# A change to a kernel

A Trainium2 kernel in raw Bass. Each change is traced through the code before it is run; then its result is given, and at the end why.

## The inputs

From the reference program:

~~~python
D_MODEL = 1024
BATCH = 1
SEQ = 256
DEPTH = 1
CHUNK = 64
Q_BLOCK = 128
DSA_HEADS = 8
DSA_HEAD_DIM = D_MODEL // DSA_HEADS
IDX_HEADS = 8
IDX_DIM = 64
IDX_TOPK_MAX = 256
GLA_HEADS = 4
GLA_DK = D_MODEL // 2 // GLA_HEADS
GLA_DV = D_MODEL // GLA_HEADS
GATE_RANK = 16
GATE_TAU = 16.0
N_EXPERTS = 32
TOP_K = 4
D_FF = D_MODEL
SWIGLU_LIMIT = 7.0
SWIGLU_ALPHA = 1.702
EXPERT_BLOCK = 128
EPS = 1e-6
IN_SIZES = (DSA_HEADS * DSA_HEAD_DIM, DSA_HEADS * DSA_HEAD_DIM, DSA_HEADS * DSA_HEAD_DIM,
            IDX_HEADS * IDX_DIM, IDX_DIM, IDX_HEADS,
            GLA_HEADS * GLA_DK, GLA_HEADS * GLA_DK, GLA_HEADS * GLA_DV, GLA_HEADS * GLA_DV,
            GATE_RANK, D_MODEL, D_MODEL)
IN_WIDTH = sum(IN_SIZES)
kernel_name = 'hybrid_dsa_gla_moe_adaln_block'
_drawn_inputs = setup_inputs
def setup_inputs(seed: int = 0) -> dict:
    key = jax.random.key(seed)
    ks = jax.random.split(key, 24)
    D = D_MODEL
    def nrm(k, shape, scale):
        return jax.random.normal(k, shape, jnp.float32) * scale
    return {
        'x': nrm(ks[0], (BATCH, SEQ, D), 1.0),
        'c': nrm(ks[1], (BATCH, D), 1.0),
        'w_ada': nrm(ks[2], (DEPTH, D, 6 * D), D ** -0.5),
        'b_ada': nrm(ks[3], (DEPTH, 6 * D), 0.02),
        'norm1_g': 1.0 + nrm(ks[4], (DEPTH, D), 0.02),
        'w_in': nrm(ks[5], (DEPTH, D, IN_WIDTH), D ** -0.5),
        'w_gate_lr': nrm(ks[6], (DEPTH, GATE_RANK, GLA_HEADS * GLA_DK), GATE_RANK ** -0.5),
        'b_gate': nrm(ks[7], (DEPTH, GLA_HEADS * GLA_DK), 0.1),
        'gla_norm_g': 1.0 + nrm(ks[8], (DEPTH, GLA_DV), 0.02),
        'w_branch_a': nrm(ks[9], (DEPTH, DSA_HEADS * DSA_HEAD_DIM, D), (DSA_HEADS * DSA_HEAD_DIM) ** -0.5),
        'w_branch_b': nrm(ks[10], (DEPTH, GLA_HEADS * GLA_DV, D), (GLA_HEADS * GLA_DV) ** -0.5),
        'w_out': nrm(ks[11], (DEPTH, D, D), D ** -0.5),
        'norm2_g': 1.0 + nrm(ks[12], (DEPTH, D), 0.02),
        'router_w': nrm(ks[13], (DEPTH, D, N_EXPERTS), D ** -0.5),
        'router_b': nrm(ks[14], (DEPTH, N_EXPERTS), 0.01),
        'w_gate_up': nrm(ks[15], (DEPTH, N_EXPERTS, D, 2 * D_FF), D ** -0.5),
        'b_gate_up': nrm(ks[16], (DEPTH, N_EXPERTS, 2 * D_FF), 0.02),
        'w_down': nrm(ks[17], (DEPTH, N_EXPERTS, D_FF, D), D_FF ** -0.5),
        'b_down': nrm(ks[18], (DEPTH, N_EXPERTS, D), 0.02),
        'final_g': 1.0 + nrm(ks[19], (D,), 0.02),
    }
def setup_inputs(seed=0):
    import zlib
    import numpy as np
    out = dict(_drawn_inputs(seed))
    spreads = {}
    factors = {'gla_norm_g': 3.889,
     'b_gate_up': 6.732,
     'b_down': 8.0,
     'final_g': 7.897,
     'router_b': 3.764}
    for name, (base, spread) in spreads.items():
        noise = np.random.default_rng([zlib.crc32(name.encode()), seed]).standard_normal(out[name].shape)
        drawn = base * np.exp(spread * noise) if base else spread * noise
        out[name] = __import__('jax').numpy.asarray(drawn.astype(out[name].dtype))
    for name, factor in factors.items():
        out[name] = (out[name] * factor).astype(out[name].dtype)
    return out
~~~

## The kernel

This version passes the check below. Parts that the changes do not touch are left out, as marked.

~~~python
import itertools
import math
from contextlib import ExitStack
import concourse.bass as bass
from concourse import mybir
F32 = mybir.dt.float32
I32 = mybir.dt.int32
BF16 = mybir.dt.bfloat16
ALU = mybir.AluOpType
ACT = mybir.ActivationFunctionType
AX = mybir.AxisListType
ds = bass.ds
P = 128
CHUNK = 64
EPS = 1e-6
IDX_DIM = 64
GATE_TAU = 16.0
TOP_K = 4
LIMIT = 7.0
ALPHA = 1.702
GATE_MOST = LIMIT / (1.0 + math.exp(-ALPHA * LIMIT))
HIDDEN = -1.0e30
GONE = -3.0e38
PAD = -2.0e38
SLOTS = 64
PLAN = (
# ... lines 27 to 44 left out
NUMBER = {name: n for n, (name, _) in enumerate(PLAN)}
TAKER = dict(PLAN)
FIRST = ["ada0", "ada1", "ada2", "colA", "xT0", "xT2", "ada3", "colB", "xT1", "xT3"]
TAKEN = [(name, TAKER[name]) for name in FIRST] + PLAN[10:]
OUT_COUNT = {name: 1 + sum(1 for _, w in TAKEN[:n] if w == who) for n, (name, who) in enumerate(TAKEN)}
PIECES = (
# ... lines 51 to 58 left out
PIECE_NO = {(kind, c): n for n, (kind, c, _) in enumerate(PIECES)}
def hybrid_block(nc, x, c, w_ada, b_ada, norm1_g, w_in, w_gate_lr, b_gate, gla_norm_g, w_branch_a, w_branch_b, w_out,
                 norm2_g, router_w, router_b, w_gate_up, b_gate_up, w_down, b_down, final_g, out):
    _, T, D = x.shape
    TT, KT = T // P, D // P
    H = D // P
    IH = 8
    GH = 4
    DV = D // GH
    NCH = T // CHUNK
    RANK = w_gate_lr.shape[1]
    E = w_gate_up.shape[1]
    MAXB = E + T * TOP_K // SLOTS
# ... lines 72 to 74 left out
    col, at = {}, 0
# ... lines 76 to 78 left out
    def columns(w, a, n):
        return w[0, :, a:a + n].rearrange("(k p) n -> p k n", p=P)
    def piece_source(kind, i):
        w = {"ada": w_ada, "wa": w_branch_a, "wb": w_branch_b, "wo": w_out}.get(kind, w_in)
        return columns(w, col.get(kind, 0) + 512 * i, 512)
    x2_store = nc.dram_tensor("x2_store", [T, D], F32, kind="Internal").ap()
    with ExitStack() as ctx:
        KB = 1024
        base = 16512
        def sb(name, at_kb, shape, dt=F32):
            return nc.alloc_sbuf_tensor_at(name, shape, dt, offset=base + int(at_kb * KB))
        def sem(name):
            return ctx.enter_context(nc.semaphore(name))
# ... lines 92 to 97 left out
        G = sb("G", 72, [P, GH * T])
        qe = sb("qe", 76, [P, GH, T])
        ke = sb("ke", 80, [P, GH, T])
        kd = sb("kd", 84, [P, GH, T])
        kdt = sb("kdt", 88, [P, TT, GH * P])
        S = [None, sb("S1", 72, [P, GH * DV]), sb("S2", 84, [P, GH * DV]), sb("S3", 92, [P, GH * DV])]
        z = sb("z", 84, [P, GH * T])
        wiT = sb("wiT", 88, [IH, T])
        softp = sb("softp", 88, [P, GH * T])
        reset = sb("reset", 92, [P, GH * T])
        AT = sb("AT", 96, [P, 512])
        qiT = sb("qiT", 98, [P, IH // 2, T])
# ... lines 110 to 114 left out
        qaT = sb("qaT", 120, [P, H, T])
        gaT = sb("gaT", 120, [P, KT, T])
        junk = sb("junk", 120, [P, D])
        kaT = sb("kaT", 128, [P, H, T])
        gmT = sb("gmT", 128, [P, KT, T])
        va = sb("va", 136, [P, TT, D])
        mergedT = sb("mergedT", 136, [P, KT, T])
        yb = sb("yb", 144, [P, TT, D])
        bgu = sb("bgu", 144, [3 * E, 2 * D])
        xn = sb("xn", 152, [P, TT, D])
        rel = [sb(f"rel{i}", 152 + 2 * i, [P, 512]) for i in range(2)]
        ojunk = sb("ojunk", 166, [P, DV])
        yaT = sb("yaT", 152, [P, H, T])
        ybT = sb("ybT", 160, [P, KT, T])
        h2T = sb("h2T", 160, [P, KT, T])
        wgl = sb("wgl", 160, [RANK, GH * P])
        wsm = sb("wsm", 162, [P, KT, P])
        lrT = sb("lrT", 167, [RANK, T])
        prob = [sb(f"prob{i}", 168 + 2 * i, [P, 512]) for i in range(4)]
        probT = [sb(f"probT{i}", 176 + 2 * i, [P, 512]) for i in range(4)]
        gt1 = sb("gt1", 168, [P, D])
        sc2g = sb("sc2g", 172, [P, D])
        sh2 = sb("sh2", 176, [P, D])
        gt2 = sb("gt2", 180, [P, D])
        score = [sb("score0", 184, [P, P]), sb("score1", 184.5, [P, T])]
        work = [[sb("work00", 185.5, [P, P]), sb("work01", 186, [P, P])],
                [sb("work10", 186.5, [P, T]), sb("work11", 187.5, [P, T])]]
        keep = [sb("keep0", 188.5, [P, P]), sb("keep1", 189, [P, T])]
        modq = [sb(f"modq{i}", 184 + 2 * i, [P, 512]) for i in range(2)]
        tmp = sb("tmp", 188, [P, 512])
        fgb = sb("fgb", 190, [P, D])
        ident = sb("ident", 194, [P, P])
        ones = sb("ones", 194.5, [P, P])
        inv32 = sb("inv32", 195, [P, P])
        stack = sb("stack", 197.0, [P, 32])
        before = sb("before", 195.5, [P, P])
        silc = sb("silc", 196, [P, KT, 32])
        gng = sb("gng", 200.75, [P, DV])
        wr = sb("wr", 201.75, [P, KT, E])
        rb = sb("rb", 202.75, [1, E])
        m_at = [203.0]
        def small(name, shape, dt=F32):
            n = 1
            for s in shape[1:]:
                n *= s
            t = sb(name, m_at[0], shape, dt)
            m_at[0] += (n * 4 + 31) // 32 * 32 / KB
            assert base + m_at[0] * KB <= 229368
            return t
        params = small("params", [P, 4 * KT + GH])
        ccol, bcol = params[:, 0:KT], params[:, KT:3 * KT]
        g1, bg = params[:, 3 * KT:4 * KT], params[:, 4 * KT:4 * KT + GH]
        csig = small("csig", [P, KT])
        gain1 = small("gain1", [P, KT])
        shift1 = small("shift1", [P, KT])
        wis = small("wis", [P, TT, IH])
        gsum = small("gsum", [P, GH, NCH])
        decay = small("decay", [P, GH, NCH])
        top8 = [small(f"top8_{i}", [P, 8]) for i in range(2)]
        mx = small("mx", [P, 24])
# ... lines 175 to 253 left out
        bank = [ctx.enter_context(nc.psum_tensor(f"bank{i}", [P, 512], F32)) for i in range(8)]
# ... lines 255 to 257 left out
        tile_full = sem("tile_full")
        out_act = sem("out_act")
        out_dve = sem("out_dve")
        piece_in = [sem(f"piece_in{i}") for i in range(NP2)]
        x_in, wsm_in, wgl_in, late_in = (sem(n) for n in ("x_in", "wsm_in", "wgl_in", "late_in"))
# ... lines 263 to 302 left out
        def tile(name):
            return bank[NUMBER[name] % 8]
        def wait_tile(eng, name):
            eng.wait_ge(tile_full, NUMBER[name] + 1)
        def wait_read(eng, name):
            if name.startswith("sum"):
                eng.wait_ge(modq_ready, int(name[3:]) + 1)
            else:
                wait_tile(eng, name)
        def wait_out(eng, name):
            eng.wait_ge(out_act if TAKER[name] == "A" else out_dve, OUT_COUNT[name])
        class Steps:
            def __init__(self, eng, own):
                self.eng, self.own, self.count, self.last = eng, own, {}, None
            def __call__(self, ins, signal=None):
                signal = signal or self.own
                ins.then_inc(signal, 1)
                self.count[signal.name] = self.count.get(signal.name, 0) + 1
                self.last = (signal, self.count[signal.name])
            def settle(self):
                self.eng.wait_ge(*self.last)
        block = ctx.enter_context(nc.Block())
        @block.sync
        def _(sp):
            def load_expert_piece(e, j):
                if j < 8:
                    w = w_gate_up[0, e, (j // 2) * 2 * P:(j // 2 + 1) * 2 * P, :].rearrange("(p r) n -> p r n", r=2)
                    sp.dma_start(gu_slot[j][:], w[:, j % 2, :]).then_inc(gu_in[j], 16)
                else:
                    i = j - 8
                    w = w_down[0, e, (i // 2) * 4 * P:(i // 2 + 1) * 4 * P, :].rearrange("(p r) n -> p r n", r=4)
                    sp.dma_start(dn_slot[i][:], w[:, 2 * (i % 2):2 * (i % 2) + 2, :]).then_inc(dn_in[i], 16)
            def land(e, n):
                w, rows, r = ((w_gate_up, slice(n * 2 * P, (n + 1) * 2 * P), 2) if n < 4 else
                              (w_down, slice((n - 4) * 4 * P, (n - 3) * 4 * P), 4))
                src = w[0, e, rows, :] if isinstance(e, int) else w[0, ds(e, 1), rows, :].rearrange("a p n -> (a p) n")
                sp.dma_start(landing[n % 3][:].rearrange("p a n -> p (a n)"),
                             src.rearrange("(p r) n -> p (r n)", r=r)).then_inc(unit_landed[n], 16)
            for n, (kind, i, last) in enumerate(PIECES):
                if n >= NP2:
                    wait_read(sp, PIECES[n - NP2][2])
                sp.dma_start(piece[n % NP2][:], piece_source(kind, i)).then_inc(piece_in[n % NP2], 16)
                if n == 3:
                    sp.dma_start(wsm[:, :, 0:96], columns(w_in, col["ki"], 96)).then_inc(wsm_in, 16)
                    sp.dma_start(wsm[:, :, 96:P], columns(w_in, col["lr"], 32)).then_inc(wsm_in, 16)
                if n == 4:
                    sp.dma_start(wgl[:], w_gate_lr[0]).then_inc(wgl_in, 16)
                if n == 7:
                    sp.dma_start(gng[:], gla_norm_g[0:1, :].to_broadcast([P, DV])).then_inc(late_in, 16)
                    sp.dma_start(wr[:], router_w[0].rearrange("(k p) n -> p k n", p=P)).then_inc(late_in, 16)
                    sp.dma_start(rb[:], router_b[0:1, :]).then_inc(late_in, 16)
                if kind in ("wa", "wb"):
                    wait_tile(sp, "o3")
                    load_expert_piece(0, 8 + 2 * (kind == "wb") + i)
            for j in range(8):
                user = [last for n, (_, _, last) in enumerate(PIECES) if n % NP2 == j // 2][-1]
                wait_read(sp, user)
                load_expert_piece(0, j)
            second_unit_in_place = [gu_in[1], gu_in[3], gu_in[5], gu_in[7], dn_in[1], dn_in[3]]
            for t in range(TT):
                sp.wait_ge(x2_ready, 2 * t + 2)
                sp.dma_start(x2_store[t * P:(t + 1) * P, :], xs[:, t, :]).then_inc(x2_kept, 16)
# ... lines 365 to 369 left out
            def expert_at(place):
                return sp.value_load(table_x[0:1, place:place + 1] if isinstance(place, int) else table_x[0:1, ds(place, 1)], min_val=0, max_val=E - 1)
            def land_rest(place):
                expert = expert_at(place)
                for n in range(3, 6):
                    sp.wait_ge(second_unit_in_place[n - 3], 16 * place + 16)
                    land(expert, n)
# ... lines 377 to 393 left out
            for t in range(TT):
                for q in range(2):
                    cols_ = slice(512 * q, 512 * q + 512)
                    sp.wait_ge(scaled_dve if t else scaled_act, q + 1)
                    sp.dma_start(out[0, t * P:(t + 1) * P, cols_], final[:, t, cols_]).then_inc(stored, 16)
# ... lines 399 to 481 left out
        def _(act):
            step = Steps(act, act_step)
            A = nc.scalar.activation
            act.dma_start(param_rows[0:KT, :], c[0].rearrange("(k p) -> k p", p=P)).then_inc(param_in, 16)
            act.dma_start(param_rows[KT:3 * KT, :], b_ada[0, 0:2 * D].rearrange("(k p) -> k p", p=P)).then_inc(param_in, 16)
            act.dma_start(param_rows[3 * KT:4 * KT, :], norm1_g[0].rearrange("(k p) -> k p", p=P)).then_inc(param_in, 16)
            act.dma_start(param_rows[4 * KT:4 * KT + GH, :], b_gate[0].rearrange("(h p) -> h p", p=P)).then_inc(param_in, 16)
            act.dma_start(xs[:], x[0].rearrange("(t p) n -> p t n", p=P)).then_inc(x_in, 16)
            def take(name, *ops):
                wait_tile(act, name)
                for n, (o, i, f, kw) in enumerate(ops):
                    ins = A(o, i, f, **kw)
                    if n == len(ops) - 1:
                        step(ins, out_act)
                    else:
                        step(ins)
            act.wait_ge(param_full, 1)
            step(A(params[:], bank[7][:, 0:4 * KT + GH], ACT.Copy), param_out)
            step.settle()
            step(A(csig[:], ccol, ACT.Sigmoid), csig_ready)
            act.wait_ge(x_in, 16)
            for t in range(TT):
                step(A(xn[:, t, :], xs[:, t, :], ACT.Square, accum_out=sq[:, t:t + 1]), xss_ready)
            act.wait_ge(xvar_ready, 1)
            step(A(root[:, 0:TT], sqe[:, 0:TT], ACT.Sqrt), xroot_ready)
            for i in range(4):
                take(f"ada{i}", (modp[i][:], tile(f"ada{i}")[:], ACT.Copy, {}))
            act.wait_ge(gain1_ready, 1)
            take("xT1", *[(hT[:, k, 0:P], tile("xT1")[:, (k % 4) * P:(k % 4 + 1) * P], ACT.Identity,
                           dict(scale=gain1[:, k:k + 1], bias=shift1[:, k:k + 1])) for k in range(4, 8)])
            take("small", (kiT[0:64, :], tile("small")[0:64, 0:T], ACT.Copy, {}),
                 (kiT[64:P, :], tile("small")[0:64, 0:T], ACT.Copy, {}),
                 (wiT[:], tile("small")[64:64 + IH, 0:T], ACT.Copy, dict(scale=float(IH) ** -0.5)),
                 (lrT[:], tile("small")[96:96 + RANK, 0:T], ACT.Copy, {}))
            for i in range(2):
                take(f"qi{i}", (qiT[:, 2 * i:2 * i + 2, :].rearrange("p a b -> p (a b)"), tile(f"qi{i}")[:], ACT.Copy,
                                dict(scale=IDX_DIM ** -0.5)))
            take("wi", (wis[:].rearrange("p t h -> p (t h)"), tile("wi")[:, 0:TT * IH], ACT.Copy, {}))
            for i in range(2):
                take(f"z{i}", *[(z[:, (2 * i + j) * T:(2 * i + j + 1) * T], tile(f"z{i}")[:, j * T:(j + 1) * T], ACT.Identity,
                                 dict(bias=bg[:, 2 * i + j:2 * i + j + 1])) for j in range(2)])
            step.settle()
            step(A(softp[:], z[:], ACT.Abs))
            step.settle()
            step(A(softp[:], softp[:], ACT.Exp, scale=-1.0))
            step.settle()
            step(A(softp[:], softp[:], ACT.Ln, bias=1.0), softp_ready)
            def take_qk(dst, kind, i):
                take(f"{kind}{i}", (dst[:, 2 * i:2 * i + 2, :].rearrange("p a b -> p (a b)"), tile(f"{kind}{i}")[:], ACT.Copy, {}))
            def take_rows(dst, kind, i):
                cc, t = divmod(i, TT)
                take(f"{kind}{i}", (dst[:, t, 512 * cc:512 * cc + 512], tile(f"{kind}{i}")[:], ACT.Copy, {}))
            take_qk(qaT, "qa", 0)
            take_qk(qaT, "qa", 1)
# ... lines 536 to 550 left out
            for t in range(TT):
                take(f"kdT{t}", (kdt[:, t, :], tile(f"kdT{t}")[:], ACT.Copy, {}))
            take("AT", (AT[:], tile("AT")[:], ACT.Copy, {}))
            take_qk(kaT, "ka", 2)
            take_qk(kaT, "ka", 3)
# ... lines 556 to 559 left out
            def exps(g):
                n, w = (4, P) if g < 2 else (2, 2 * P)
                act.wait_ge(nmx_ready, g + 1)
                for j in range(n):
                    ins = A(prob[g % 4][:, j * w:(j + 1) * w], prob[g % 4][:, j * w:(j + 1) * w], ACT.Exp,
                            bias=nmx[:, 4 * g + j:4 * g + j + 1], accum_out=esum[:, 4 * g + j:4 * g + j + 1])
                    step(ins, exp_ready if j == n - 1 else None)
            def gate_sig(i):
                cc, t = divmod(i, TT)
                wait_tile(act, f"gb{i}")
                step(A(yb[:, t, 512 * cc:512 * cc + 512], tile(f"gb{i}")[:], ACT.Sigmoid), gsig_ready)
            def take_probT(g):
                if g >= 4:
                    wait_tile(act, f"ya{g - 4}")
                take(f"pt{g}", (probT[g % 4][:], tile(f"pt{g}")[:], ACT.Copy, {}))
            def take_ya(i):
                t, half = divmod(i, 2)
                take(f"ya{i}", (yaT[:, 4 * half:4 * half + 4, t * P:(t + 1) * P],
                                tile(f"ya{i}")[:].rearrange("p (h q) -> p h q", h=4), ACT.Copy, {}))
# ... lines 579 to 604 left out
            def take_sig(dst, kind, i):
                take(f"{kind}{i}", (dst[:, 2 * i:2 * i + 2, :].rearrange("p a b -> p (a b)"), tile(f"{kind}{i}")[:], ACT.Sigmoid, {}))
            def take_T(dst, kind, i):
                t, half = divmod(i, 2)
                take(f"{kind}{i}", (dst[:, 4 * half:4 * half + 4, t * P:(t + 1) * P],
                                    tile(f"{kind}{i}")[:].rearrange("p (h q) -> p h q", h=4), ACT.Copy, {}))
# ... lines 611 to 621 left out
            def square_sum(t, cc):
                act.wait_ge(x2_ready, 2 * t + cc + 1)
                step.settle()
                step(A(junk[:, 0:512], xs[:, t, 512 * cc:512 * cc + 512], ACT.Square, accum_out=sq[:, 2 * cc + t:2 * cc + t + 1]),
                     x2ss_ready)
            def norm_root(t):
                act.wait_ge(x2var_ready, t + 1)
                step(A(root[:, t:t + 1], sqe[:, t:t + 1], ACT.Sqrt), x2root_ready)
            def take_partial(t):
                take(f"rp{t}", (rpart[:, t * P:(t + 1) * P], tile(f"rp{t}")[:, 0:P], ACT.Copy, {}))
# ... lines 632 to 657 left out
            act.wait_ge(wt_full, 1)
            A(wT[:], x_bank[:, 0:P], ACT.Copy).then_inc(wt_out, 1)
            act.wait_ge(tables_ready, 1)
            act.wait_ge(part_ready, 3 * TT)
            nb = act.value_load(table_n, min_val=E, max_val=MAXB)
            def act_block(g1_, g2_):
                act.wait_ge(gu_full, g1_)
                A(sig[:], gu_bank[0][:], ACT.Sigmoid, scale=ALPHA).then_inc(sig_ready, 1)
                if g2_ is not None:
                    act.wait_ge(gath_full, g2_)
                    A(gx[:], x_bank[:], ACT.Copy).then_inc(gx_out, 1)
                act.wait_ge(actT_full, g1_)
                A(actT[:].rearrange("p c s -> p (c s)"), a_bank[:], ACT.Copy).then_inc(actT_out, 1)
                if g2_ is not None:
                    act.wait_ge(gxT_full, g2_)
                    A(xg[:].rearrange("p j s -> p (j s)"), x_bank[:], ACT.Copy).then_inc(xg_out, 1)
                act.wait_ge(selwT_full, g1_)
                A(slot_w3[:], gu_bank[0][:, T:T + 3], ACT.Copy, accum_out=slot_w[:])
                act.wait_ge(sc_full, g1_)
                A((selT if g2_ is not None else selwT)[:], gu_bank[0][:, 0:T], ACT.Copy).then_inc(selw_out, 1)
                if g2_ is not None:
                    for i in range(3):
                        act.wait_ge(yrest_ready[i], g1_)
                        A(ypart[i][:], a_bank[:], ACT.Copy).then_inc(ypart_ready[i], 1)
            with act.Fori(0, act.snap(nb - 1)) as g:
                act_block(act.snap(g + 1), act.snap(g + 2))
# ... lines 684 to 698 left out
        def _(dve):
            V = nc.vector
            step = Steps(dve, dve_step)
            def chain(ins, signal=None):
                step(ins, signal)
                step.settle()
            def inverse_root(n, count, seen, var_ready, root_ready, first=0, done=None):
                c_ = slice(first, first + n)
                dve.wait_ge(*seen)
                chain(V.tensor_scalar(sqe[:, c_], sq[:, c_], 1.0 / count, EPS, ALU.mult, ALU.add), var_ready)
                dve.wait_ge(root_ready, 1 if n > 1 else first + 1)
                chain(V.reciprocal(rt_a[:, c_], root[:, c_]))
                chain(V.tensor_tensor(rt_b[:, c_], rt_a[:, c_], rt_a[:, c_], ALU.mult))
                chain(V.tensor_tensor(rt_b[:, c_], rt_b[:, c_], sqe[:, c_], ALU.mult))
                chain(V.tensor_scalar(rt_b[:, c_], rt_b[:, c_], -0.5, 1.5, ALU.mult, ALU.add))
                chain(V.tensor_tensor(rs[:, c_], rt_a[:, c_], rt_b[:, c_], ALU.mult), done)
# ... lines 715 to 725 left out
            def take_xT(i):
                t, half = divmod(i, 2)
                wait_tile(dve, f"xT{i}")
                for j in range(4):
                    k = 4 * half + j
                    step(V.tensor_scalar(hT[:, k, t * P:(t + 1) * P], tile(f"xT{i}")[:, j * P:(j + 1) * P],
                                         gain1[:, k:k + 1], shift1[:, k:k + 1], ALU.mult, ALU.add), out_dve if j == 3 else None)
            take_xT(0)
            take_xT(2)
            wait_tile(dve, "colB")
            chain(V.tensor_tensor(gain1[:, 4:8], tile("colB")[:, 0:4], bcol[:, KT + 4:2 * KT], ALU.add), out_dve)
            chain(V.tensor_tensor(gain1[:, 4:8], gain1[:, 4:8], g1[:, 4:8], ALU.mult), gain1_ready)
# ... lines 738 to 805 left out
            def logits(g):
# ... lines 807 to 813 left out
                L = prob[g % 4][:].rearrange("p (h s) -> p h s", h=n)
# ... lines 815 to 818 left out
            def normalize(g):
                n, w = (4, P) if g < 2 else (2, T)
                dve.wait_ge(exp_ready, g + 1)
                chain(V.reciprocal(erec[:, 4 * g:4 * g + n], esum[:, 4 * g:4 * g + n]))
                for j in range(n):
                    step(V.tensor_scalar(prob[g % 4][:, j * w:(j + 1) * w], prob[g % 4][:, j * w:(j + 1) * w],
                                         erec[:, 4 * g + j:4 * g + j + 1], None, ALU.mult), prob_ready if j == n - 1 else None)
            def gate(i):
                cc, t = divmod(i, TT)
                dst = yb[:, t, 512 * cc:512 * cc + 512]
                dve.wait_ge(gsig_ready, i + 1)
                chain(V.tensor_tensor(dst, tile(f"gb{i}")[:], dst, ALU.mult), out_dve)
                dst = dst.rearrange("p (h v) -> p h v", h=2)
                step(V.tensor_tensor(dst, dst, gng[:].unsqueeze(1).to_broadcast([P, 2, DV]), ALU.mult))
# ... lines 833 to 860 left out
            def take_sum(r):
                cols_ = slice(512 * (r % 2), 512 * (r % 2) + 512)
                dst = (gt1, sh2, sc2g, gt2)[r // 2][:, cols_]
                wait_tile(dve, f"ab{r}")
                if r // 2 == 2:
                    chain(V.tensor_tensor(dst, tile(f"ab{r}")[:], dst, ALU.mult))
                    step(V.tensor_tensor(dst, dst, fgb[:, cols_], ALU.add), out_dve)
                else:
                    step(V.tensor_tensor(dst, tile(f"ab{r}")[:], dst, ALU.add), out_dve)
            def take_wa(i):
                wait_tile(dve, f"wa{i}")
                wait_out(dve, f"ga{i}")
                step(V.tensor_tensor(mergedT[:, 2 * i:2 * i + 2, :].rearrange("p a b -> p (a b)"), tile(f"wa{i}")[:],
                                     gaT[:, 2 * i:2 * i + 2, :].rearrange("p a b -> p (a b)"), ALU.mult), out_dve)
            def take_wb(i):
                m = mergedT[:, 2 * i:2 * i + 2, :].rearrange("p a b -> p (a b)")
                wait_tile(dve, f"wb{i}")
                chain(V.tensor_tensor(tmp[:], tile(f"wb{i}")[:], gmT[:, 2 * i:2 * i + 2, :].rearrange("p a b -> p (a b)"),
                                      ALU.mult), out_dve)
                chain(V.tensor_tensor(m, m, tmp[:], ALU.add), merged_ready)
            def take_wo(i):
                cc, t = divmod(i, TT)
                xv = xs[:, t, 512 * cc:512 * cc + 512]
                wait_tile(dve, f"wo{i}")
                chain(V.tensor_tensor(tmp[:], tile(f"wo{i}")[:], gt1[:, 512 * cc:512 * cc + 512], ALU.mult), out_dve)
                chain(V.tensor_tensor(xv, xv, tmp[:], ALU.add), x2_ready)
                cols_ = slice(512 * cc, 512 * cc + 512)
                step(V.tensor_tensor(h2[:, t, cols_], xv, sc2g[:, cols_], ALU.mult))
            def second_norm(t):
                dve.wait_ge(x2ss_ready, 2 * t + 2)
                chain(V.tensor_tensor(sq[:, t:t + 1], sq[:, t:t + 1], sq[:, TT + t:TT + t + 1], ALU.add))
                inverse_root(1, D, (x2ss_ready, 2 * t + 2), x2var_ready, x2root_ready, first=t)
                for half in range(2):
                    cols_ = slice(512 * half, 512 * half + 512)
                    step(V.scalar_tensor_tensor(h2[:, t, cols_], h2[:, t, cols_], rs[:, t:t + 1], sh2[:, cols_],
                                                ALU.mult, ALU.add), h2_ready)
            def weigh(r):
                n = PIECE_NO["ada", 4 + r]
                w, dst = piece[n % NP2], modq[r % 2]
                dve.wait_ge(piece_in[n % NP2], 16 * (n // NP2 + 1))
                if r >= 2:
                    wait_tile(dve, f"ab{r - 2}")
                chain(V.tensor_scalar(dst[:], w[:, 0, :], csig[:, 0:1], None, ALU.mult))
                for k in range(1, KT):
                    chain(V.scalar_tensor_tensor(dst[:], w[:, k, :], csig[:, k:k + 1], dst[:], ALU.mult, ALU.add),
                          modq_ready if k == KT - 1 else None)
# ... lines 907 to 1007 left out
            def select(e):
                for t in range(TT):
                    ins = V.tensor_scalar(pick[:, t, :], iota[:], slot_id[:, t, ds(e, 1)], None, ALU.is_equal)
                ins.then_inc(sel_ready, 1)
            def select_weights(e):
                for t in range(TT):
                    slot = slot0[:, t:t + 1] if e is None else slot_id[:, t, ds(e, 1)]
                    V.tensor_scalar(chosen2[:, t, :, :], iota[:].unsqueeze(1).to_broadcast([P, 2, SLOTS]), slot, None, ALU.is_equal)
                one = (wpart[:, 0:1, :] if e is None else wpart[:, ds(e, 1), :]).rearrange("p a b -> p (a b)")
                V.tensor_copy(wtcol[:], one).then_inc(selw_ready, 1)
# ... lines 1018 to 1026 left out
            def subtract_part(i):
                for t in range(TT):
                    if i:
                        dve.wait_ge(part_ready, 2 * TT)
                        dve.wait_ge(left_ready, TT)
                        step(V.tensor_tensor(part[2][:, t, :], left[:, t, :], part[1][:, t, :], ALU.subtract), part_ready)
                    else:
                        dve.wait_ge(part_ready, t + 1)
                        step(V.tensor_tensor(left[:, t, :], h2[:, t, :], part[0][:, t, :], ALU.subtract), left_ready)
# ... lines 1036 to 1045 left out
            def activation(g1_):
                dve.wait_ge(gu_full, g1_)
                V.tensor_scalar(gu_bank[1][:], gu_bank[1][:], LIMIT + 1.0, 1.0 - LIMIT, ALU.min, ALU.max).then_inc(ucl_ready, 1)
                dve.wait_ge(sig_ready, g1_)
                V.scalar_tensor_tensor(gcl[:], gu_bank[0][:], LIMIT, sig[:], ALU.min, ALU.mult).then_inc(gs_ready, 1)
                dve.wait_ge(gs_ready, g1_)
                dve.wait_ge(ucl_ready, g1_)
                V.scalar_tensor_tensor(act_t[:], gcl[:], GATE_MOST, gu_bank[1][:], ALU.min, ALU.mult).then_inc(act_ready, 1)
            def scale_y(into, after, signal):
                dve.wait_ge(y_full, after)
                dve.wait_ge(selw_out, after)
                V.scalar_tensor_tensor(into[:], a_bank[:], slot_w[:], gt2q[:], ALU.mult, ALU.mult).then_inc(signal, 1)
            with dve.Fori(0, dve.snap(nb - 1)) as g:
                g1_ = dve.snap(g + 1)
# ... lines 1060 to 1066 left out
                dve.wait_ge(selwT_full, g1_)
                V.tensor_scalar(esel[:], ones[0:3 * E, 0:SLOTS], of_block[:, ds(g + 1, 1)], None, ALU.mult).then_inc(esel_ready, 1)
                select_weights(e)
                scale_y(a_bank, dve.snap(g + 2), yrest_ready[0])
# ... lines 1071 to 1077 left out
            for t in range(TT):
                dve.wait_ge(last_full, t + 1)
                for q in range(2):
                    cols_ = slice(512 * q, 512 * q + 512)
                    step(V.tensor_tensor(xs[:, t, cols_], sum_bank[t][q][:], xs[:, t, cols_], ALU.add), add_done)
            dve.wait_ge(fg_in, 16)
# ... lines 1084 to 1088 left out
            for q in range(2):
                cols_ = slice(512 * q, 512 * q + 512)
                step(V.scalar_tensor_tensor(final[:, 1, cols_], xs[:, 1, cols_], rs[:, 1:2], fgl[:, cols_], ALU.mult, ALU.mult),
                     scaled_dve)
        @block.tensor
        def _(pe):
            M = nc.tensor.matmul
            filled = [0]
            def keep_busy(into, n):
                for _ in range(n):
                    M(into[:], bias3[:, 0:P], bias3[:, 0:512], start=True, stop=True)
            def begin(name):
                assert PLAN[filled[0]][0] == name, (PLAN[filled[0]][0], name)
                if filled[0] >= 8:
                    wait_out(pe, PLAN[filled[0] - 8][0])
                filled[0] += 1
                return tile(name)
            def full(ins):
                ins.then_inc(tile_full, 1)
            def arrived(kind, c):
                n = PIECE_NO[kind, c]
                pe.wait_ge(piece_in[n % NP2], 16 * (n // NP2 + 1))
                return piece[n % NP2]
            def modulation_part(name, a):
                w = arrived("ada", a)
                ps = begin(name)
                for r in range(2):
                    for q in range(4):
                        k = 4 * r + q
                        ins = M(ps[32 * q:32 * q + 32, :], silc[:, k, :], w[:, k, :], start=(r == 0), stop=(r == 1),
                                tile_position=(0, 32 * q))
                full(ins)
            def by_feature(kind, c, src):
                w = arrived(kind, c)
                for j in range(2):
                    ps = begin(f"{kind}{2 * c + j}")
                    for f in range(2):
                        for k in range(KT):
                            a = (2 * j + f) * P
                            ins = M(ps[:, f * T:(f + 1) * T], w[:, k, a:a + P], src[:, k, :], start=(k == 0), stop=(k == KT - 1))
                    full(ins)
            def by_token(kind, c, src):
                w = arrived(kind, c)
                for t in range(TT):
                    ps = begin(f"{kind}{2 * c + t}")
                    for k in range(KT):
                        ins = M(ps[:], src[:, k, t * P:(t + 1) * P], w[:, k, :], start=(k == 0), stop=(k == KT - 1))
                    full(ins)
            def transposes(name, src, t, half):
                ps = begin(name)
                for j in range(4):
                    a = (4 * half + j) * P
                    ins = nc.tensor.transpose(ps[:, j * P:(j + 1) * P], src[:, t, a:a + P], ident[:])
                full(ins)
            pe.wait_ge(consts_ready, 1)
            pe.wait_ge(param_in, 64)
            nc.tensor.transpose(bank[7][:, 0:4 * KT + GH], param_rows[:], ident[0:4 * KT + GH, 0:4 * KT + GH]).then_inc(param_full, 1)
            pe.wait_ge(silc_ready, 1)
            def modulation_columns(ps, a, i):
                wait_out(pe, f"ada{i}")
                for f in range(4):
                    ins = M(ps[:, a + f:a + f + 1], modp[i][:, f * P:(f + 1) * P], inv32[:, 0:1], start=True, stop=True)
                return ins
            modulation_part("ada0", 0)
            modulation_part("ada1", 1)
            for i in range(4):
                t, half = divmod(i, 2)
                pe.wait_ge(xn_ready, t + 1)
                transposes(f"xT{i}", xn, t, half)
            modulation_part("ada2", 2)
            ps = begin("colA")
            for i in range(3):
                ins = modulation_columns(ps, 4 * i, i)
            full(ins)
            modulation_part("ada3", 3)
            full(modulation_columns(begin("colB"), 0, 3))
            pe.wait_ge(wsm_in, 32)
            ps = begin("small")
            for k in range(KT):
                if k == 0:
                    wait_out(pe, "xT2")
                elif k == 4:
                    wait_out(pe, "xT1")
                    wait_out(pe, "xT3")
                ins = M(ps[:, 0:T], wsm[:, k, :], hT[:, k, :], start=(k == 0), stop=(k == KT - 1))
            full(ins)
            by_feature("qi", 0, hT)
            wait_out(pe, "small")
            ps = begin("wi")
            for t in range(TT):
                ins = M(ps[:, t * IH:(t + 1) * IH], wiT[:, t * P:(t + 1) * P], ident[0:IH, 0:IH], start=True, stop=True)
            full(ins)
            pe.wait_ge(wgl_in, 16)
            for i in range(2):
                ps = begin(f"z{i}")
                for j in range(2):
                    h = 2 * i + j
                    ins = M(ps[:, j * T:(j + 1) * T], wgl[:, h * P:(h + 1) * P], lrT[:], start=True, stop=True)
                full(ins)
            by_feature("qa", 0, hT)
            wait_out(pe, "qi1")
            def index_products(t, names, heads):
                w = P if t == 0 else T
                banks_ = []
                for name in names:
                    banks_.append(begin(name))
                for j in range(len(heads[0])):
                    for b_ in range(2):
                        h = heads[b_][j]
                        r = 64 * (h % 2)
                        ins = M(banks_[b_][:, j * w:(j + 1) * w], qiT[r:r + 64, h // 2, t * P:(t + 1) * P], kiT[r:r + 64, 0:w],
                                start=True, stop=True)
                        if j == len(heads[0]) - 1:
                            full(ins)
            index_products(0, ("sx0", "sx1"), ((0, 2, 4, 6), (1, 3, 5, 7)))
            index_products(1, ("sy0", "sy1"), ((0, 2), (1, 3)))
# ... lines 1205 to 1209 left out
            for t in range(TT):
                ps = begin(f"kdT{t}")
                pe.wait_ge(kd_ready, 2)
                for h in range(GH):
                    ins = nc.tensor.transpose(ps[:, h * P:(h + 1) * P], kd[:, h, t * P:(t + 1) * P], ident[:])
                full(ins)
            ps = begin("AT")
            wait_out(pe, "kb1")
            for m, h in itertools.product(range(NCH // 2), range(GH)):
                for n in (2 * m, 2 * m + 1):
                    r = 64 * (n % 2)
                    a = (h * 2 + n // 2) * CHUNK
                    ins = M(ps[r:r + 64, a:a + CHUNK], ke[:, h, n * CHUNK:(n + 1) * CHUNK], qe[:, h, n * CHUNK:(n + 1) * CHUNK],
                            start=True, stop=True)
            full(ins)
            by_feature("ka", 1, hT)
            by_token("vb", 0, hT)
            by_token("vb", 1, hT)
            def state_half(n, half):
                cn = n - 1
                r, t = 64 * (cn % 2), cn // 2
                ps = tile(f"s{n}{'ab'[half]}")
                for j in range(2):
                    h = 2 * half + j
                    yield M(ps[:, j * DV:(j + 1) * DV], kdt[r:r + 64, t, h * P:(h + 1) * P], vb[r:r + 64, t, h * DV:(h + 1) * DV],
                            start=True, stop=True)
# ... lines 1236 to 1250 left out
            def logit_products(g):
                ps = begin(f"lg{g}")
                if g < 2:
                    t, w, heads = 0, P, range(4 * g, 4 * g + 4)
                else:
                    t, w, heads = 1, T, range(2 * (g - 2), 2 * (g - 2) + 2)
                for j, h in enumerate(heads):
                    ins = M(ps[:, j * w:(j + 1) * w], qaT[:, h, t * P:(t + 1) * P], kaT[:, h, 0:w], start=True, stop=True)
                full(ins)
            def prob_transposes(g):
                ps = begin(f"pt{g}")
                pe.wait_ge(prob_ready, g + 1)
                for j in range(4):
                    ins = nc.tensor.transpose(ps[:, j * P:(j + 1) * P], prob[g % 4][:, j * P:(j + 1) * P], ident[:])
                full(ins)
            def attend(i):
                ps = begin(f"ya{i}")
                t, half = divmod(i, 2)
                if t == 0:
                    wait_out(pe, f"pt{i}")
                    for j in range(4):
                        h = 4 * half + j
                        ins = M(ps[:, j * P:(j + 1) * P], va[:, 0, h * P:(h + 1) * P], probT[i][:, j * P:(j + 1) * P],
                                start=True, stop=True)
                else:
                    wait_out(pe, f"pt{3 + 2 * half}")
                    for j in range(4):
                        h = 4 * half + j
                        g = 2 + h // 2
                        for s_ in range(TT):
                            a = ((h % 2) * 2 + s_) * P
                            ins = M(ps[:, j * P:(j + 1) * P], va[:, s_, h * P:(h + 1) * P], probT[g % 4][:, a:a + P],
                                    start=(s_ == 0), stop=(s_ == TT - 1))
                full(ins)
            wait_out(pe, "va3")
            logit_products(0)
# ... lines 1287 to 1296 left out
            by_token("gb", 1, hT)
            for g in range(2, 6):
                prob_transposes(g)
            pe.wait_ge(at_masked, 2)
            wait_out(pe, "s3b")
            for i in range(4):
                t, half = divmod(i, 2)
                ps = begin(f"o{i}")
                for j in range(2):
                    h = 2 * half + j
                    vcols = slice(h * DV, (h + 1) * DV)
                    for n in (2 * t, 2 * t + 1):
                        r = 64 * (n % 2)
                        a = (h * 2 + n // 2) * CHUNK
                        ins = M(ps[r:r + 64, j * DV:(j + 1) * DV], AT[r:r + 64, a:a + CHUNK], vb[r:r + 64, t, vcols],
                                start=True, stop=(n == 0))
                    for n in (2 * t, 2 * t + 1):
                        r = 64 * (n % 2)
                        if n > 0:
                            ins = M(ps[r:r + 64, j * DV:(j + 1) * DV], qe[:, h, n * CHUNK:(n + 1) * CHUNK], S[n][:, vcols],
                                    start=False, stop=True)
                full(ins)
            attend(2)
            attend(3)
            def add_parts(r):
                ps = begin(f"ab{r}")
                pe.wait_ge(modq_ready, r + 1)
                full(M(ps[:], ones[:], modq[r % 2][:], start=True, stop=True))
            by_feature("ga", 0, hT)
            by_feature("ga", 1, hT)
            add_parts(0)
            for i in range(4):
                t, half = divmod(i, 2)
                wait_out(pe, f"o{2 * t + 1}")
                transposes(f"yT{i}", yb, t, half)
            r = 2
# ... lines 1333 to 1338 left out
            for t in range(TT):
                for c in range(2):
                    w = arrived("wo", c)
                    ps = begin(f"wo{2 * c + t}")
                    for k in range(KT):
                        ins = M(ps[:], mergedT[:, k, t * P:(t + 1) * P], w[:, k, :], start=(k == 0), stop=(k == KT - 1))
                    full(ins)
                if t == 0:
                    add_parts(7)
            pe.wait_ge(late_in, 48)
            pe.wait_ge(bias3_ready, 1)
            for t in range(TT):
                for half in range(2):
                    pe.wait_ge(h2_ready, 2 * t + half + 1)
                    transposes(f"hh{2 * t + half}", h2, t, half)
                ps = begin(f"rp{t}")
                keep_busy(ps, 3 if t else 7)
                for r in range(2):
                    wait_out(pe, f"hh{2 * t + r}")
                    for q in range(4):
                        k = 4 * r + q
                        ins = M(ps[32 * q:32 * q + 32, 0:P], wr[:, k, :], h2T[:, k, t * P:(t + 1) * P], start=(r == 0), stop=(r == 1))
                full(ins)
                ps = begin(f"rl{t}")
                M(ps[:, 0:E], ones[0:1, :], rb[:], start=True, stop=False)
                wait_out(pe, f"rp{t}")
                full(M(ps[:, 0:E], rpart[:, t * P:(t + 1) * P], stack[:], start=False, stop=True))
# ... lines 1366 to 1376 left out
            full(ins)
            def gather(into):
                for t in range(TT):
                    for q in range(2):
                        ins = M(into[64 * q:64 * q + 64, :], sel[:, t, :], h2[:, t, 512 * q:512 * q + 512],
                                start=(t == 0), stop=(t == TT - 1))
                ins.then_inc(gath_full, 1)
            def gather_transposes(into):
                for j in range(4):
                    ins = nc.tensor.transpose(into[:, j * P:(j + 1) * P],
                                              gx[:].rearrange("p (m i r) -> p m r i", m=2, r=2)[:, j // 2, j % 2, :], ident[:])
                ins.then_inc(gxT_full, 1)
# ... lines 1389 to 1401 left out
            def block_tables():
                ps = begin("te")
                pe.wait_ge(places_ready, 1)
                for (a, b), which, rows in zip(zip(ends, ends[1:]), (expert_no, place16, expert_no, first1, blocks_col),
                                               (of_block, of_block, by_place, by_place, ones)):
                    M(ps[0:1, a:b], which[0:E, :], rows[0:E, 0:b - a], start=True, stop=True)
                full(M(ps[:, 256:256 + E], first_w[:], ident[0:E, 0:E], start=True, stop=True))
            def weight_transposes():
                pe.wait_ge(wts_ready, TT)
                nc.tensor.transpose(x_bank[:, 0:P], wts4[:].rearrange("p t q e -> p (t q e)"), ident[:]).then_inc(wt_full, 1)
            def scatter(t):
                for i in range(3):
                    for q in range(2):
                        ins = M(sum_bank[t][q][:], selT[64 * q:64 * q + 64, t * P:(t + 1) * P], ypart[i][64 * q:64 * q + 64, :],
                                start=False, stop=False)
                return ins
            def scatter_last(t):
                for q in range(2):
                    ins = M(sum_bank[t][q][:], selwT[64 * q:64 * q + 64, t * P:(t + 1) * P], ysb[64 * q:64 * q + 64, :],
                            start=False, stop=True)
                return ins
            def bias_rows():
                for i in range(4):
                    t, q = divmod(i, 2)
                    M(sum_bank[t][q][:], wT[E * i:E * (i + 1), :], bd[E * i:E * (i + 1), 512 * q:512 * q + 512], start=False, stop=False,
                      tile_position=(E * i, 0))
# ... lines 1428 to 1446 left out
            def next_rows(g2_):
                pe.wait_ge(sel_ready, g2_)
                sources = [(t, i) for t in range(TT) for i in range(3)]
                for t, i in sources:
                    for q in range(2):
                        ins = M(x_bank[64 * q:64 * q + 64, :], pick[:, t, :], part[i][:, t, 512 * q:512 * q + 512],
                                start=(t == 0 and i == 0), stop=(t == TT - 1 and i == 2))
                        if t == 0 and i == 0 and q == 0:
                            ins.then_inc(gu_used[KT - 1], 1)
                ins.then_inc(gath_full, 1)
# ... lines 1457 to 1509 left out
_INS = ['x', 'c', 'w_ada', 'b_ada', 'norm1_g', 'w_in', 'w_gate_lr', 'b_gate', 'gla_norm_g', 'w_branch_a', 'w_branch_b',
        'w_out', 'norm2_g', 'router_w', 'router_b', 'w_gate_up', 'b_gate_up', 'w_down', 'b_down', 'final_g']
def kernel(**inputs):
# ... lines 1513 to 1517 left out
    for name in _INS:
        a = np.ascontiguousarray(inputs[name])
        arrays[f"in_{name}"] = a
        args.append(nc.dram_tensor(f"in_{name}", a.shape, mybir.dt.from_np(a.dtype), kind="ExternalInput").ap())
    out = nc.dram_tensor("out_0", inputs['x'].shape, F32, kind="ExternalOutput").ap()
# ... lines 1523 to 1526 left out
~~~

## The check

Each version is built for the chip and then run in the instruction-level simulator with its race detector on. The run must end, and the outputs must be finite and agree with the reference within bounds. A version can fail by a data race, a semaphore race, a deadlock, NaN or inf, wrong values, a read of memory that it has not written, or a refusal by the build. The simulator fills memory that was never written with NaN and refuses most reads of bytes that still belong to an earlier tile.

## Change 1, to the kernel above

~~~diff
--- before.py
+++ after.py
@@ -127,9 +127,9 @@
         yaT = sb("yaT", 152, [P, H, T])
         ybT = sb("ybT", 160, [P, KT, T])
         h2T = sb("h2T", 160, [P, KT, T])
-        wgl = sb("wgl", 160, [RANK, GH * P])
+        wgl = sb("wgl", 160, [P, 2 * P])
         wsm = sb("wsm", 162, [P, KT, P])
-        lrT = sb("lrT", 167, [RANK, T])
+        lrT = sb("lrT", 167, [P, T])
         prob = [sb(f"prob{i}", 168 + 2 * i, [P, 512]) for i in range(4)]
         probT = [sb(f"probT{i}", 176 + 2 * i, [P, 512]) for i in range(4)]
         gt1 = sb("gt1", 168, [P, D])
@@ -346,7 +346,8 @@
                     sp.dma_start(wsm[:, :, 0:96], columns(w_in, col["ki"], 96)).then_inc(wsm_in, 16)
                     sp.dma_start(wsm[:, :, 96:P], columns(w_in, col["lr"], 32)).then_inc(wsm_in, 16)
                 if n == 4:
-                    sp.dma_start(wgl[:], w_gate_lr[0]).then_inc(wgl_in, 16)
+                    for i in range(2):
+                        sp.dma_start(wgl[64 * i:64 * i + RANK, :], w_gate_lr[0, :, 2 * i * P:2 * (i + 1) * P]).then_inc(wgl_in, 16)
                 if n == 7:
                     sp.dma_start(gng[:], gla_norm_g[0:1, :].to_broadcast([P, DV])).then_inc(late_in, 16)
                     sp.dma_start(wr[:], router_w[0].rearrange("(k p) n -> p k n", p=P)).then_inc(late_in, 16)
@@ -512,7 +513,7 @@
             take("small", (kiT[0:64, :], tile("small")[0:64, 0:T], ACT.Copy, {}),
                  (kiT[64:P, :], tile("small")[0:64, 0:T], ACT.Copy, {}),
                  (wiT[:], tile("small")[64:64 + IH, 0:T], ACT.Copy, dict(scale=float(IH) ** -0.5)),
-                 (lrT[:], tile("small")[96:96 + RANK, 0:T], ACT.Copy, {}))
+                 *[(lrT[64 * i:64 * i + RANK, :], tile("small")[96:96 + RANK, 0:T], ACT.Copy, {}) for i in range(2)])
             for i in range(2):
                 take(f"qi{i}", (qiT[:, 2 * i:2 * i + 2, :].rearrange("p a b -> p (a b)"), tile(f"qi{i}")[:], ACT.Copy,
                                 dict(scale=IDX_DIM ** -0.5)))
@@ -1109,9 +1110,13 @@
                 n = PIECE_NO[kind, c]
                 pe.wait_ge(piece_in[n % NP2], 16 * (n // NP2 + 1))
                 return piece[n % NP2]
-            def modulation_part(name, a):
+            def warm_up(into, n):
+                for _ in range(n):
+                    M(into[:], ones[:], reset[:, 0:512], start=True, stop=True)
+            def modulation_part(name, a, fillers):
+                ps = begin(name)
+                warm_up(ps, fillers)
                 w = arrived("ada", a)
-                ps = begin(name)
                 for r in range(2):
                     for q in range(4):
                         k = 4 * r + q
@@ -1143,25 +1148,28 @@
             pe.wait_ge(consts_ready, 1)
             pe.wait_ge(param_in, 64)
             nc.tensor.transpose(bank[7][:, 0:4 * KT + GH], param_rows[:], ident[0:4 * KT + GH, 0:4 * KT + GH]).then_inc(param_full, 1)
+            warm_up(bank[0], 2)
             pe.wait_ge(silc_ready, 1)
             def modulation_columns(ps, a, i):
                 wait_out(pe, f"ada{i}")
                 for f in range(4):
                     ins = M(ps[:, a + f:a + f + 1], modp[i][:, f * P:(f + 1) * P], inv32[:, 0:1], start=True, stop=True)
                 return ins
-            modulation_part("ada0", 0)
-            modulation_part("ada1", 1)
+            modulation_part("ada0", 0, 0)
+            modulation_part("ada1", 1, 3)
             for i in range(4):
                 t, half = divmod(i, 2)
                 pe.wait_ge(xn_ready, t + 1)
                 transposes(f"xT{i}", xn, t, half)
-            modulation_part("ada2", 2)
+            modulation_part("ada2", 2, 2)
             ps = begin("colA")
             for i in range(3):
                 ins = modulation_columns(ps, 4 * i, i)
             full(ins)
-            modulation_part("ada3", 3)
-            full(modulation_columns(begin("colB"), 0, 3))
+            modulation_part("ada3", 3, 2)
+            ps = begin("colB")
+            warm_up(ps, 1)
+            full(modulation_columns(ps, 0, 3))
             pe.wait_ge(wsm_in, 32)
             ps = begin("small")
             for k in range(KT):
@@ -1178,13 +1186,14 @@
             for t in range(TT):
                 ins = M(ps[:, t * IH:(t + 1) * IH], wiT[:, t * P:(t + 1) * P], ident[0:IH, 0:IH], start=True, stop=True)
             full(ins)
-            pe.wait_ge(wgl_in, 16)
-            for i in range(2):
-                ps = begin(f"z{i}")
-                for j in range(2):
-                    h = 2 * i + j
-                    ins = M(ps[:, j * T:(j + 1) * T], wgl[:, h * P:(h + 1) * P], lrT[:], start=True, stop=True)
-                full(ins)
+            pe.wait_ge(wgl_in, 32)
+            z_banks = [begin(f"z{i}") for i in range(2)]
+            for j in range(2):
+                for i in range(2):
+                    ins = M(z_banks[i][:, j * T:(j + 1) * T], wgl[64 * i:64 * i + RANK, j * P:(j + 1) * P], lrT[64 * i:64 * i + RANK, :],
+                            start=True, stop=True, tile_position=(64 * i, 0))
+                    if j == 1:
+                        full(ins)
             by_feature("qa", 0, hT)
             wait_out(pe, "qi1")
             def index_products(t, names, heads):
@@ -1309,12 +1318,15 @@
                         r = 64 * (n % 2)
                         a = (h * 2 + n // 2) * CHUNK
                         ins = M(ps[r:r + 64, j * DV:(j + 1) * DV], AT[r:r + 64, a:a + CHUNK], vb[r:r + 64, t, vcols],
-                                start=True, stop=(n == 0))
+                                start=(j == 0), stop=(n == 0 and j == 1))
+                for j in range(2):
+                    h = 2 * half + j
+                    vcols = slice(h * DV, (h + 1) * DV)
                     for n in (2 * t, 2 * t + 1):
                         r = 64 * (n % 2)
                         if n > 0:
                             ins = M(ps[r:r + 64, j * DV:(j + 1) * DV], qe[:, h, n * CHUNK:(n + 1) * CHUNK], S[n][:, vcols],
-                                    start=False, stop=True)
+                                    start=False, stop=(j == 1))
                 full(ins)
             attend(2)
             attend(3)
~~~

### Trace

1. Hunks in order.
 - `wgl` goes from `[RANK, GH * P]` to `[P, 2 * P]` at 160 KB. `lrT` goes from `[RANK, T]` to `[P, T]` at 167 KB.
 - SP issues two `wgl` DMAs, to partitions 0-15 and 64-79, both incrementing `wgl_in`.
 - ACT take "small" writes `lrT` twice.
 - PE gets `warm_up`. `modulation_part` takes `fillers` and calls `begin` before `arrived`.
 - Fillers: 2 into `bank[0]`, then 0, 3, 2, 2 for ada0..ada3, and 1 in colB.
 - PE z products: both banks begun first, `tile_position=(64 * i, 0)`, wait raised from 16 to 32.
 - PE o tiles: loop split, with start only at j = 0 and stop only at j = 1.

2. Space for `wgl` and `lrT`. `wgl` is 256 fp32 = 1 KB per partition (160 to 161), previously 2 KB. `lrT` is T*4 = 1 KB (167 to 168), unchanged. The neighbours are `xn` (152-160), `wsm` (162-166), `ojunk` (166-167) and `prob0` (168). No column range grows; only partitions 64-79 are new. `ybT` and `h2T` cover 160 onward, but `ybT` is filled from the yT tiles, which PE issues long after the z products in program order, and TensorE matmuls complete in program order. That overlay stays closed.

3. `wgl` contents. For i=0, columns 0:256 go to partitions 0-15. For i=1, columns 256:512 go to partitions 64-79. The matmul for (i, j) reads `wgl[64 * i:64 * i + RANK, j * P:(j + 1) * P]`, which is original column 256i + 128j = hP with h = 2i + j. This matches the old `h * P`. The two DMAs sum to 32, and `pe.wait_ge(wgl_in, 32)` asks for the full count, so no partial count can satisfy it. Source and destination shapes are both [16, 256].

4. `lrT` writes. ACT reads PSUM partitions 96-111 and writes 0-15 and 64-79. Both starts are multiples of 32, and kiT's second copy already moves 0-63 to 64-127. In `take`, `n == len(ops) - 1` puts `out_act` on the fifth op; the fourth increments `act_step`. PE's `wait_out(pe, "small")` precedes the wi and z products. Does it cover the fourth op? ScalarE's queue is strict FIFO, and kiT and wiT already reach PE behind the last op's signal. `OUT_COUNT` counts tiles, not ops, so one out_act per tile still holds. `Steps.count` grows by one with the extra op, so later `settle` calls see a consistent number.

5. z banks. PE's order gives ada0=0, ada1=1, xT0..3=2..5, ada2=6, colA=7, ada3=8, colB=9, small=10, qi0=11, qi1=12, wi=13, z0=14, z1=15. So z0 is in bank 6 and z1 in bank 7. `begin("z0")` waits for ada2's output and `begin("z1")` for colA's, both earlier work that depends on no z tile. Issue order is (j0,z0), (j0,z1), (j1,z0), (j1,z1). `full` fires on the third for z0 (tile_full 15) and on the fourth for z1 (16). ACT waits for 15 and then 16. Since matmuls end in order, 15 means both halves of z0 are in.

6. Could the row tiles collide? Row tile 0 writes only bank 6 and row tile 64 writes only bank 7. The Trainium skill's page "PSUM — Partial Sum Buffer" names two row tiles in one bank and quadrant as the collision; here the banks differ. ACT may read bank 6 while PE finishes bank 7, also different. K = 16 at start partition 64 matches `tile_position` row 64, with weights and moving operand both starting there. Output starts at partition 0, column tile 0. Each half's start clears bits over the bank, but the other half is complete by itself and nothing later accumulates.

7. `begin` before `arrived`. ada0..ada2 are numbers 0, 1, 6, so `begin` waits for nothing. ada3 is number 8 and waits for ada0's output. ACT takes ada0 after `xroot_ready`'s op, whose inputs come from x and DVE, not from ada3. The wait set is unchanged, merely reordered, so no cycle forms.

8. Filler destinations. The two early fillers go to bank 0 after the parameter transpose in bank 7; ACT reads bank 7, a separate bank. ada0 then starts afresh in bank 0 with r = 0, start=True in every quadrant. Three fillers in bank 1 precede ada1, two in bank 6 precede ada2, and two in bank 0 precede ada3 after ada0's release. colB is in bank 1, and its `begin` waits for ada1's output. After its filler, columns 0:4 are rewritten with start=True, and DVE reads `tile("colB")[:, 0:4]` only. Each tile's `full` comes after its real matmuls, so no filler value is consumed.

9. Filler sources. `ones[:]` is [128,128] and `reset[:, 0:512]` is [128,512] fp32, legal for one bank. Who writes `reset` before the first filler? PE has waited for `consts_ready` and `param_in`. The writer of `reset` is in the omitted constant setup, as is the increment of `consts_ready`, so this cannot be closed from print. Its name and its [P, GH*T] shape suggest a constant. Its 92-96 KB range is shared in print only with S3, a later GLA state, and PE's fillers precede that state's matmuls. If the write came after `consts_ready`, the result would be an unordered or unwritten read.

10. o tiles, t = 0, bank B. j=0: n=0 writes rows 0-63, columns 0-255 with start, clearing that bank's bits in quadrants 0 and 1. n=1 does the same for quadrants 2 and 3. j=1: both write columns 256-511 without start. Are those bits clear? The PSUM page says start clears the whole 2 KiB bank on the written quadrants, so they are, and the products overwrite. No start follows, so j=0 sums keep their bits. The second loop then adds n=1 for j=0 and j=1 onto set bits.

11. t = 1: n=2 and n=3 behave alike, and both receive `qe`·`S[n]` for each j. `S[0]` is None and is guarded by `n > 0`. h and `vcols` are recomputed in the second loop. For n = 0, the stop falls at j=1 in the first loop; for the others, at j=1 in the second. Does the j=0 half lacking its own stop matter? The page states that stop has no observable effect on hardware, and the last write per bank and quadrant carries it. The row tiles at 0 and 64 share this bank but write separate quadrants, which that page's measurements leave clean.

12. Weighing. Indices, counts, bank order and written bits all agree. The riskiest new access is the filler read of `reset`. The printed line standing before it is `pe.wait_ge(consts_ready, 1)`, while the write itself is unseen. A lesser risk is a rule on stop regions. If it fails, a race or an unwritten read of `reset` comes first. The forecast is a pass.

Verdict before the run: it passes the check (chance of passing: 77 in 100).

### Result

The version passed the check. It also gave the right result on a Trainium2 chip.

## Why change 1 passed

A near version failed with a data race:

~~~text
PsumBankConflict: PSUM bank conflict (core 0): PE WRITE(bank6) and the earlier PE WRITE(bank6) both use PSUM bank 6, partitions 0-31, and nothing orders them: the earlier instruction is PE instruction #118 and engine PE is only synchronized with PE instructions through #83. PSUM collision: two Tensor Engine matmuls from different row tiles (stationary operands at SBUF partitions 0 and 32, tiling mode 32x128) write the same PSUM bank quadrant (partitions 0-127 and 0-127) without ordering. The PE array runs different row tiles of one tiling mode concurrently; on trn2 this is NRT error 1004 (PSUM_COLLISION) at 4 or more fp32 columns per matmul and silently wrong sums at 1-2 columns.
[cut]
~~~

From that version to this one (the hunks that bear on the fault; 2 others are left out):

~~~diff
--- before.py
+++ after.py
@@ -128,5 +128,5 @@
         ybT = sb("ybT", 160, [P, KT, T])
         h2T = sb("h2T", 160, [P, KT, T])
-        wgl = sb("wgl", 160, [P, P])
+        wgl = sb("wgl", 160, [P, 2 * P])
         wsm = sb("wsm", 162, [P, KT, P])
         lrT = sb("lrT", 167, [P, T])
@@ -347,6 +347,6 @@
                     sp.dma_start(wsm[:, :, 96:P], columns(w_in, col["lr"], 32)).then_inc(wsm_in, 16)
                 if n == 4:
-                    for h in range(GH):
-                        sp.dma_start(wgl[32 * h:32 * h + RANK, :], w_gate_lr[0, :, h * P:(h + 1) * P]).then_inc(wgl_in, 16)
+                    for i in range(2):
+                        sp.dma_start(wgl[64 * i:64 * i + RANK, :], w_gate_lr[0, :, 2 * i * P:2 * (i + 1) * P]).then_inc(wgl_in, 16)
                 if n == 7:
                     sp.dma_start(gng[:], gla_norm_g[0:1, :].to_broadcast([P, DV])).then_inc(late_in, 16)
@@ -514,5 +514,5 @@
                  (kiT[64:P, :], tile("small")[0:64, 0:T], ACT.Copy, {}),
                  (wiT[:], tile("small")[64:64 + IH, 0:T], ACT.Copy, dict(scale=float(IH) ** -0.5)),
-                 *[(lrT[32 * h:32 * h + RANK, :], tile("small")[96:96 + RANK, 0:T], ACT.Copy, {}) for h in range(GH)])
+                 *[(lrT[64 * i:64 * i + RANK, :], tile("small")[96:96 + RANK, 0:T], ACT.Copy, {}) for i in range(2)])
             for i in range(2):
                 take(f"qi{i}", (qiT[:, 2 * i:2 * i + 2, :].rearrange("p a b -> p (a b)"), tile(f"qi{i}")[:], ACT.Copy,
@@ -1187,12 +1187,12 @@
                 ins = M(ps[:, t * IH:(t + 1) * IH], wiT[:, t * P:(t + 1) * P], ident[0:IH, 0:IH], start=True, stop=True)
             full(ins)
-            pe.wait_ge(wgl_in, 16 * GH)
+            pe.wait_ge(wgl_in, 32)
             z_banks = [begin(f"z{i}") for i in range(2)]
-            for h in (0, 2, 1, 3):
-                i, j = divmod(h, 2)
-                ins = M(z_banks[i][:, j * T:(j + 1) * T], wgl[32 * h:32 * h + RANK, :], lrT[32 * h:32 * h + RANK, :], start=True,
-                        stop=True, tile_position=(32 * h, 0))
-                if j == 1:
-                    full(ins)
+            for j in range(2):
+                for i in range(2):
+                    ins = M(z_banks[i][:, j * T:(j + 1) * T], wgl[64 * i:64 * i + RANK, j * P:(j + 1) * P], lrT[64 * i:64 * i + RANK, :],
+                            start=True, stop=True, tile_position=(64 * i, 0))
+                    if j == 1:
+                        full(ins)
             by_feature("qa", 0, hT)
             wait_out(pe, "qi1")
~~~

The most fragile place is the z products, which now run in row tiles. Bank 6 holds z0 and bank 7 holds z1. In this version `tile_position=(64 * i, 0)` ties the row tile to the bank index `i`: both matmuls into `z_banks[0]` use row tile 0 and both into `z_banks[1]` use row tile 64. Neither z bank is written from two row tiles.

The near version used `tile_position=(32 * h, 0)` with `i, j = divmod(h, 2)`. Heads 0 and 1 (row tiles 0 and 32) then shared z0's bank, and heads 2 and 3 (64 and 96) shared z1's. The message names PE writes to bank 6, stationary operands at SBUF partitions 0 and 32, tiling mode 32x128; the pair is likely the z0 matmuls of heads 0 and 1. Issuing in the order `(0, 2, 1, 3)` did not order them.

The rule is in the message and in the Trainium skill's PSUM page: different row tiles of one tiling mode may not write one bank and quadrant without ordering.

The o tiles also changed. The j = 0 start clears the bank's bits in its quadrants, the j = 1 product overwrites, and all `S[n]` additions follow. How the near version wrote the o tiles is not printed, and the printed part of its message does not speak of them.

The trace in hindsight. The forecast was right. Step 6 decided it: row tile 0 writes only bank 6 and row tile 64 only bank 7.

Step 11 is wrong in "which that page's measurements leave clean": the clean runs on different quadrants paired two different engines, and the guide the page quotes says that different row tiles cannot access one bank at the same time. That the row tiles at 0 and 64 write separate quadrants is true of the `AT` products, with 64-row operands. The `qe[:, h, ...]` and `S[n][:, vcols]` products contract over all 128 partitions, so they are no 64-row tiles; they follow in the same quadrants.

Step 9 rested on left-out lines: the write of `reset` and the increment of `consts_ready` are not printed. The pass settles that doubt for the checker, and the right result on the chip agrees. The pass also settles step 12's doubt about a rule on stop regions.

To carry over. When small-K matmuls are moved into row tiles, list the row tile and the PSUM bank of each matmul, and check that no bank and quadrant receives unordered writes from two row tiles of one tiling mode; interleaving the issue order does not separate them.
